# A change to a kernel

A Trainium2 kernel in raw Bass. Each change is traced through the code before it is run; then its result is given, and at the end why.

## The inputs

From the reference program:

~~~python
D_MODEL = 1024
BATCH = 1
SEQ = 256
DEPTH = 2
GDN_HEADS = 8
GDN_DK = 128
GDN_DV = 128
GDN_QK = GDN_HEADS * GDN_DK
GDN_WIDTH = GDN_HEADS * GDN_DV
GDN_CONV_CH = 2 * GDN_QK + GDN_WIDTH
CONV_WIDTH = 5
CHUNK = 64
DIFF_HEADS = 8
DIFF_DH = 64
DIFF_DV = 2 * DIFF_DH
DIFF_QK = DIFF_HEADS * 2 * DIFF_DH
DIFF_WIDTH = DIFF_HEADS * DIFF_DV
Q_BLOCK = 128
ROPE_THETA = 500000.0
ROPE_DIM = DIFF_DH // 4
EPS = 1e-6
_SEG = (GDN_QK, GDN_QK, GDN_WIDTH, 4 * GDN_HEADS, GDN_WIDTH,
        DIFF_QK, DIFF_QK, DIFF_WIDTH, DIFF_WIDTH, D_MODEL, D_MODEL)
N_IN = sum(_SEG)
SPLIT_IDX = tuple(sum(_SEG[:i + 1]) for i in range(len(_SEG) - 1))
DEPTH_2 = 1
MIX_WIDTH = D_MODEL
POOL_WIDTH = MIX_WIDTH // 2
POOL_WINDOWS = (2, 4, 8, 16)
N_POOL_GROUPS = len(POOL_WINDOWS)
POOL_GROUP_DIM = POOL_WIDTH // N_POOL_GROUPS
ATTN_WIDTH = MIX_WIDTH - POOL_WIDTH
HEAD_DIM = 64
N_ATTN_HEADS = ATTN_WIDTH // HEAD_DIM
DILATED_BRANCHES = ((128, 1), (512, 4), (2048, 16))
ATTN_BLOCK = 128
def setup_inputs(seed=0):
    out = dict(first_inputs(seed))
    for name, value in second_inputs(seed + 1).items():
        if name != "x":
            out[name + "_2"] = value
    return out
def setup_inputs(seed=0):
    import zlib
    import numpy as np
    out = dict(_drawn_inputs(seed))
    spreads = {}
    factors = {'diff_subln_w': 3.834,
     'b_router_2': 2.678,
     'b_gate_up_2': 8.0,
     'b_down_2': 8.0,
     'g_ple_2': 7.592}
    for name, (base, spread) in spreads.items():
        noise = np.random.default_rng([zlib.crc32(name.encode()), seed]).standard_normal(out[name].shape)
        drawn = base * np.exp(spread * noise) if base else spread * noise
        out[name] = __import__('jax').numpy.asarray(drawn.astype(out[name].dtype))
    for name, factor in factors.items():
        out[name] = (out[name] * factor).astype(out[name].dtype)
    return out
~~~

## The kernel

This version passes the check below. Parts that the changes do not touch are left out, as marked.

~~~python
import math
from contextlib import ExitStack
import numpy as np
import concourse.bass as bass
from concourse import mybir
F32 = mybir.dt.float32
I32 = mybir.dt.int32
ALU = mybir.AluOpType
ACT = mybir.ActivationFunctionType
AXX = mybir.AxisListType.X
P = 128
S = 256
NT = S // P
D = 1024
KC = D // P
DEPTH = 2
H = 8
PAIRS = 4
NB = 512
# ... lines 20 to 27 left out
GATES = Z_B + D
BASE = 16
LOW, TOP = 4, 3
EPS = 1e-6
NE = 32
# ... lines 33 to 39 stand in the diff
NEG = -1e30
DIFF_SCALE = 64 ** -0.5
C_ID, C_TRI, C_STRICT, C_IOTA, C_LVL = 0, 128, 384, 512, 640
# ... lines 43 to 46 left out
C_N = C_MISC + 12
V_NORM, V_MIX, V_FFN, V_PLE, V_FIN, V_POOL, V_N = 0, 16, 24, 32, 40, 48, 52
GRAM_UNITS = (1, 3, 4, 6)
# ... lines 50 to 55 stand in the diff
    c = np.zeros((P, C_N), np.float32)
    c[:, C_ID:C_ID + P] = j == i
# ... lines 58 to 77 left out
    band = np.zeros((S, 4, S), np.float32)
    for g, w in enumerate((2, 4, 8, 16)):
        for t in range(S):
            band[max(0, t - w + 1):t + 1, g, t] = np.float32(1.0) / np.float32(min(t + 1, w))
            band[t, g, t] -= 1.0
    q = np.arange(S)[:, None]
# ... lines 84 to 89 stand in the diff
        if dist < 0 or (dist > 128 and dist % 4):
            oh[32, m] = NEG
# ... lines 92 to 98 stand in the diff
        def sb(name, shape, dt=F32):
            return ctx.enter_context(nc.sbuf_tensor(name, shape, dt))
        sems = {}
        def s(name):
            if name not in sems:
# ... lines 104 to 111 stand in the diff
            return next(s(name) for name, signals in ONCE.items() if signal in signals)
        def await_once(eng, signal):
            for name, signals in ONCE.items():
                if signal in signals:
                    eng.wait_ge(s(name), signals.index(signal) + 1)
        class Steps:
# ... lines 118 to 121 left out
            def do(self, ins):
                self.n += 1
                ins.then_inc(self.sem, 1)
            def fence(self, but=0):
                self.eng.wait_ge(self.sem, self.base + self.n - but)
            def link(self, ins):
                self.do(ins)
                self.fence()
            def ended(self, n):
                assert self.n == n, (self.n, n)
        ds = bass.ds
# ... lines 133 to 140 left out
        ring = sb("ring", [P, RING * KC * NB])
        x = sb("x", [P, NT, D])
        hT = sb("hT", [P, KC, S])
        c_main = sb("c_main_sb", [P, C_N])
        ident = c_main[:, C_ID:C_ID + P]
        tri = c_main[:, C_TRI:C_TRI + 2 * P].rearrange("p (d j) -> p d j", d=2)
        strict = c_main[:, C_STRICT:C_STRICT + P]
        iota = c_main[:, C_IOTA:C_IOTA + P]
# ... lines 149 to 155 left out
        ones = sb("ones", [P, P])
        vec = sb("vec", [P, V_N])
        conv_wT = sb("conv_wT", [P, DEPTH * TAPS * CB])
        small = sb("small", [P, 64])
        eps, one1, ss, rstd = small[:, 0:1], small[:, 1:2], small[:, 4:6], small[:, 6:8]
# ... lines 161 to 176 left out
        rounds_i = sb("rounds_i", [P, 1], I32)
# ... lines 178 to 182 left out
        def view(at, n):
            return region[:, at:at + n]
# ... lines 185 to 191 left out
        ybT = view(2 * NT * D, KC * S).rearrange("p (k t) -> p k t", k=KC)
        mT = view(6144, KC * S).rearrange("p (k t) -> p k t", k=KC)
        W0 = 12384
        def wk(n, k=1):
            return view(W0 + int(n * NB), int(k * NB))
# ... lines 197 to 203 stand in the diff
        def qkv_unit(u):
            return conv_b[:, 2 * u:2 * u + 2, PAD:PAD + S]
# ... lines 206 to 230 left out
        T, V = units(T_f), units(V_f)
# ... lines 232 to 235 left out
        qs, oh = qsoh[:, 0:2, :], qsoh[:, 2:4, :]
# ... lines 237 to 243 left out
        band = view(6144, 2048).rearrange("p (t g c) -> p t g c", t=NT, g=4)
        mixT = view(8192, 2048).rearrange("p (k t) -> p k t", k=KC)
        pooledT = view(10240, 1024)
        count = view(11264, 512)
        wpool = view(11776, 512).rearrange("p (g c) -> p g c", g=4)
        bout = view(12288, 1024)
        bias2 = view(13312, 4096)
        qkT2 = view(17920, 512)
# ... lines 252 to 260 stand in the diff
        actT = view(6656, 512).rearrange("p (c h t) -> p c h t", c=4, h=2)
        CT, Pg = view(7168, 256).rearrange("p (t c) -> p t c", t=NT), view(7424, 256).rearrange("p (t c) -> p t c", t=NT)
        P1 = view(7680, 128).rearrange("p (t c) -> p t c", t=NT)
        wr = view(7872, 256).rearrange("p (k e) -> p k e", k=KC)
        def te(at):
            return view(at, NT * NE).rearrange("p (t e) -> p t e", t=NT)
        logits, m_gt, m_eq, msk, gates, pre0, pre1, ranks = (te(8128 + 64 * n) for n in range(8))
        top8 = view(8640, 16).rearrange("p (t e) -> p t e", t=NT)
        rt = view(8656, 16)
        gatesT = view(8672, 256)
# ... lines 271 to 283 stand in the diff
        LAYER_TILES, seen = [], [0] * SLOTS
        for pos in range(26):
            slot = pos % LAYER_SLOTS
            LAYER_TILES.append((slot, seen[slot]))
# ... lines 288 to 294 stand in the diff
            elif pos < 12:
                c = Q_B + (pos - 6) * NB
# ... lines 297 to 316 left out
        lay = "(k p) n -> p k n"
        @block.sync
        def _(sp):
            def load(dst, src, name, **kw):
                sp.dma_start(dst, src, **kw).then_inc(s(name), 16)
# ... lines 322 to 327 left out
            def gain_rows():
                for row, name in ((V_MIX, "g_mix_2"), (V_FFN, "g_ffn_2"), (V_PLE, "g_ple_2"), (V_FIN, "final_norm_w")):
                    src = a[name] if name != "final_norm_w" else a[name].rearrange("(l n) -> l n", l=1)
# ... lines 331 to 335 left out
            read = {}
            def load_tile(dst, src, slot, reader):
                if slot in read:
                    sp.wait_ge(s(read[slot][0]), read[slot][1])
                load(dst, src, f"w_in_slot{slot}")
                read[slot] = reader
            for l in range(DEPTH):
                for pos in range(26):
                    slot = LAYER_TILES[pos][0]
# ... lines 345 to 353 left out
                    if pos == 5:
                        sp.wait_ge(s("gpT_sb"), l + 1)
                        load(rows_scratch, gpT, "rows_stored")
                        sp.wait_ge(s("rows_stored"), 16 * (l + 1))
# ... lines 358 to 360 left out
                    if l == 0 and pos == 6:
                        sp.wait_ge(s("bias_rows"), H)
# ... lines 363 to 365 left out
            sp.wait_ge(s("z_gated"), 8 * DEPTH)
# ... lines 367 to 374 left out
            sp.wait_ge(s("x_added"), 4 * DEPTH)
            load(band, a["c_band"].rearrange("(t p) (g c) -> p t g c", p=P, g=4), "mix_in")
            load(count.rearrange("p (t c) -> p t c", t=NT), a["c_count"].rearrange("(t p) c -> p t c", p=P), "mix_in")
            load(wpool, a["w_pool_2"][0].rearrange("g p c -> p g c"), "mix_in")
            sp.wait_ge(s("bias_stored"), 32)
            sp.wait_ge(s("x_final"), NT)
# ... lines 381 to 438 stand in the diff
                    for kp in range(4):
                        for kk in range(2):
# ... lines 441 to 446 stand in the diff
                for k in range(n_k):
                    mm = pe.matmul(dst, lhs(k), w(k), start=(k == 0), stop=(k == n_k - 1))
                return mm
            def blk(ap):
                return lambda t, k: ap[:, t, k * P:(k + 1) * P]
            await_once(pe, "ones_set")
            pe.wait_ge(s("vec_in"), 16 * 2)
            pe.transpose(pb[0][:, 0:V_MIX], wk(0)[0:V_MIX, 0:P], ident[0:V_MIX, 0:V_MIX]).then_inc(once("vec_ps"), 1)
# ... lines 455 to 458 left out
            last.then_inc(once("taps_ps"), 1)
            for l in range(DEPTH):
# ... lines 461 to 467 left out
                if l == 0:
                    await_once(pe, "taps_sb")
# ... lines 470 to 709 left out
            def z2_part(i, parts):
                t, slot = i % 2, MIX_SLOTS[i // 2]
# ... lines 712 to 780 left out
            def mix_out(u, parts):
                t, g = divmod(u, 2)
                slot = MIX_SLOTS[4 + g]
                if parts[0] == 0:
                    await_once(pe, "pmixed")
                    if t == 0:
                        pe.wait_ge(s(f"w_in_slot{slot}"), 16 * LOADED[slot])
# ... lines 788 to 831 left out
            turned_out(3)
            mix_out(3, range(4, 7))
# ... lines 834 to 858 stand in the diff
                        mm = pe.matmul(pb[3][hf * 64:(hf + 1) * 64, :], P1[:, t, :], h2[:, t, hf * NB:(hf + 1) * NB],
                                       start=(t == 0), stop=(t == 1))
                mm.then_inc(s("gather_ps"), 1)
            def turn_gathered():
                for c in range(4):
                    mm = pe.transpose(pb[3][:, c * P:(c + 1) * P], Xs4[:, c // 2, c % 2, :], ident)
                mm.then_inc(s("XT_ps"), 1)
            def combine():
                for hf in range(2):
                    for t in range(NT):
# ... lines 869 to 903 stand in the diff
                mm.then_inc(s("CT_ps"), 1)
                pe.wait_ge(s("act"), i + 1)
                for c in range(4):
                    mm = pe.transpose(pb[0][:, c * P:(c + 1) * P], gm4[:, c, :], ident)
                mm.then_inc(s("actT_ps"), 1)
                pe.wait_ge(s("X_sb"), i + 2)
                turn_gathered()
# ... lines 911 to 941 stand in the diff
            in_layer = Steps(act, "act_layer_steps")
            in_head = Steps(act, "act_head_steps")
            in_merge = Steps(act, "act_merge_steps")
            def copies16(n, scale, bank=0):
                for j, kp in enumerate((0, 2)):
                    act.wait_ge(s("tr_ps"), 4 * n + kp + 1)
                    for kk in range(2):
                        k = 2 * kp + kk
                        dst, sc = scale(k)
                        last = act.activation(dst, pb[bank + kp][:, kk * S:(kk + 1) * S], ACT.Copy, scale=sc)
                    last.then_inc(s("tr_act"), 1)
# ... lines 953 to 959 left out
            def ss_rstd(steps):
                steps.link(act.activation(rstd, ss, ACT.Ln, bias=eps, scale=1.0 / D))
                act.activation(rstd, rstd, ACT.Exp, scale=-0.5).then_inc(s("rstd"), 1)
            def hT_with(at):
                return lambda k: (hT[:, k, :], vec[:, at(k)])
            for l in range(DEPTH):
                for off, n, src in ((R_ALOG, 16, a["a_log"][l:l + 1].rearrange("o d h -> o (d h)")),
# ... lines 967 to 969 left out
                    act.dma_start(rows[:, l * R_N + off:l * R_N + off + n], src.broadcast_to([P, n])).then_inc(s("rows_in"), 16)
            act.dma_start(c_main[:, C_MISC:C_N], a["c_main"][:, C_MISC:C_N]).then_inc(s("rows_in"), 16)
            act.dma_start(pos_i[:, :], a["positions"][0].rearrange("(t p) -> p t", p=P), allow_slow_non_contiguous=True).then_inc(s("rows_in"), 16)
            act.preload_act_table_set("natural_log_exp_and_others")
            await_once(act, "vec_ps")
            act.activation(vec[:, 0:V_MIX], pb[0][:, 0:V_MIX], ACT.Copy).then_inc(once("vec_sb"), 1)
            await_once(act, "taps_ps")
            act.activation(conv_wT[:, 0:TAPS * CB], pb[1][:, 0:TAPS * CB], ACT.Copy)
            act.activation(conv_wT[:, TAPS * CB:2 * TAPS * CB], pb[1][:, P:P + TAPS * CB], ACT.Copy).then_inc(once("taps_sb"), 1)
            await_once(act, "vec_sb")
# ... lines 980 to 984 left out
            await_once(act, "ones_set")
            for l in range(DEPTH):
# ... lines 987 to 1053 left out
                for u in range(12):
                    act.wait_ge(s("seg_ps"), l * 12 + u + 1)
                    dst = (qb, kb, vb)[u // 4]
                    act.activation(dst[:, u % 2, (u // 2 % 2) * NB:(u // 2 % 2 + 1) * NB], pb[u % 4][:, :], ACT.Copy,
                                   scale=rstd[:, u % 2:u % 2 + 1]).then_inc(s("seg_sb"), 1)
# ... lines 1059 to 1187 left out
            def pair_qk(i):
# ... lines 1189 to 1191 left out
                act.activation(qkT2, pb[4][:, :], ACT.Copy).then_inc(s("at_qkT"), 1)
# ... lines 1193 to 1205 left out
            def pair_oT(i):
                act.wait_ge(s("at_qkT_ps"), DEPTH * H + PAIRS + i + 1)
                act.activation(mixT[:, 4 + i, :], pb[4][:, 0:S], ACT.Copy).then_inc(s("at_qkT"), 1)
# ... lines 1209 to 1217 left out
            await_once(act, "pool_ps")
            act.activation(pooledT[:, 0:NB], pb[2][:, :], ACT.Copy)
            act.activation(pooledT[:, NB:2 * NB], pb[3][:, :], ACT.Copy).then_inc(once("pooled"), 1)
            await_once(act, "pmix_ps")
            for g in range(4):
                last = act.activation(mixT[:, g, :], pb[2 + g // 2][:, (g % 2) * S:(g % 2 + 1) * S], ACT.Copy,
                                      scale=vec[:, V_POOL + g:V_POOL + g + 1])
            last.then_inc(once("pmixed"), 1)
# ... lines 1226 to 1235 left out
            copies16(9, lambda k: (hT[:, k, :], vec[:, V_FFN + k:V_FFN + k + 1]))
            row_rstd(me, h2, "x_mixed")
            await_once(act, "top_neg")
# ... lines 1239 to 1246 stand in the diff
            def turned(n):
                act.wait_ge(s("XT_ps"), n)
# ... lines 1249 to 1280 stand in the diff
        @block.vector
        def _(dve):
            me = Steps(dve, "dve_steps")
# ... lines 1284 to 1288 left out
            def copies16(n, scale, bank=0):
                for kp in (1, 3):
                    dve.wait_ge(s("tr_ps"), 4 * n + kp + 1)
                    for kk in range(2):
                        dst, sc = scale(2 * kp + kk)
                        src = pb[bank + kp][:, kk * S:(kk + 1) * S]
                        last = dve.tensor_copy(dst, src) if sc is None else dve.tensor_scalar(dst, src, sc, None, ALU.mult)
                    last.then_inc(s("tr_dve"), 1)
            def normed(dst, n, row, signal):
                dve.wait_ge(s("rstd"), n)
                for t in range(NT):
                    dve.scalar_tensor_tensor(dst[:, t, :], x[:, t, :], rstd[:, t:t + 1], row, ALU.mult, ALU.mult).then_inc(s(signal), 1)
# ... lines 1301 to 1305 left out
            dve.tensor_scalar(ones[:, 0:1], ones[:, 0:1], 1.0, None, ALU.mult).then_inc(once("ones_set"), 1)
            await_once(dve, "ones_set")
            await_once(dve, "vec_sb")
            def angle_rows():
# ... lines 1310 to 1325 left out
                dve.tensor_scalar(sinb[:, :, :], sinb[:, :, :], 1.0, None, ALU.mult).then_inc(once("angles"), 1)
# ... lines 1327 to 1343 left out
            for l in range(DEPTH):
# ... lines 1345 to 1374 left out
                def conv_unit(u):
# ... lines 1376 to 1378 left out
                    for j in range(TAPS):
                        for m in range(2):
                            b = 2 * u + m
                            src, dst = conv_b[:, b, j:j + S], conv_o[u % 2][:, m * S:(m + 1) * S]
# ... lines 1383 to 1671 left out
                for u in range(4):
                    dve.wait_ge(s("xo_ps"), 4 * l + u + 1)
                    xs = x[:, u // 2, (u % 2) * NB:(u % 2 + 1) * NB]
# ... lines 1675 to 1727 left out
            for u in range(4):
                dve.wait_ge(s("xm_ps"), u + 1)
                xs = x[:, u // 2, (u % 2) * NB:(u % 2 + 1) * NB]
                dve.tensor_tensor(xs, xs, pb[MIX_BANKS[u]][:, :], ALU.add).then_inc(s("x_mixed"), 1)
            dve.wait_ge(s("x_mixed"), 4)
# ... lines 1733 to 1739 stand in the diff
            for t in range(NT):
                r2.do(dve.scalar_tensor_tensor(logits[:, t, :], pb[0][:, t * NE:(t + 1) * NE], rstd[:, t:t + 1], brow, ALU.mult, ALU.add))
            r2.fence()
# ... lines 1743 to 1745 left out
            dve.tensor_scalar(rt[:, 0:2].unsqueeze(2), top8[:, :, 0:1], -1.0, None, ALU.mult).then_inc(once("top_neg"), 1)
# ... lines 1747 to 1752 left out
            src, dst = m_eq, pre0
            for sh in (1, 2, 4, 8, 16):
                r2.do(dve.tensor_copy(dst[:, :, 0:sh], src[:, :, 0:sh]))
                r2.link(dve.tensor_tensor(dst[:, :, sh:NE], src[:, :, sh:NE], src[:, :, 0:NE - sh], ALU.add))
                src, dst = dst, (pre1 if dst is pre0 else pre0)
            for t in range(NT):
# ... lines 1759 to 1788 stand in the diff
            n_items = dve.snap(rounds * NE)
            NX = (ROUNDS + 1) * NE
            with dve.Fori(0, n_items) as i:
                in_moe.start(i * 2)
                dve.wait_ge(s("gather_ps"), i + 1)
                for t in range(NT):
                    ins = dve.tensor_scalar(Pg[:, t, :], iota, rkx_f[:, ds(i + t * NX, 1)], gx_f[:, ds(i + t * NX, 1)], ALU.is_equal, ALU.mult)
                ins.then_inc(s("onehot_g"), 1)
# ... lines 1797 to 1841 stand in the diff
        @block.gpsimd
        def _(pool):
            for l in range(DEPTH):
                hb = l * H
                pool.wait_ge(s("b_rows_in"), 16 * (l + 1))
                for n in range(H):
                    E4 = E_all[:, n].rearrange("p (d t) c -> p d t c", d=2)
                    pool.wait_ge(s("gd_ex"), hb + n + 1)
                    pool.tensor_tensor(E4, E4, tri.unsqueeze(2).broadcast_to([P, 2, NT, P]), ALU.mult).then_inc(s("gd_em"), 1)
# ... lines 1851 to 1853 left out
                for n in range(H):
                    pool.wait_ge(s("gd_kkd"), hb + n + 1)
                    for q in range(TOP):
                        if hb + n > 0:
                            pool.wait_ge(s("gd_v_ps"), (hb + n - 1) * TOP + q + 1)
                        pool.tensor_tensor(Lv[q].rearrange("p (d t) c -> p d t c", d=2),
                                           LT_all[:, n].rearrange("p (d t) c -> p d t c", d=2),
                                           lvl[:, q].unsqueeze(2).broadcast_to([P, 2, NT, P]), ALU.mult).then_inc(s("gd_lvl"), 1)
# ... lines 1862 to 1878 left out
~~~

## The check

Each version is built for the chip and then run in the instruction-level simulator with its race detector on. The run must end, and the outputs must be finite and agree with the reference within bounds. A version can fail by a data race, a semaphore race, a deadlock, NaN or inf, wrong values, a read of memory that it has not written, or a refusal by the build. The simulator fills memory that was never written with NaN and refuses most reads of bytes that still belong to an earlier tile.

## Change 1, to the kernel above

~~~diff
--- before.py
+++ after.py
@@ -33,7 +33,9 @@
 TOPK = 4
 CAP = 64
 ROUNDS = S // CAP
-SLOTS = 6
+SLOTS = 8
+SEQ = (4, 3, 2, 1, 6, 7, 0, 5)
+GROUP = 4
 RING = 5
 LAYER_SLOTS = 3
 ROPE_HALF = 8
@@ -50,6 +52,8 @@
 V_BANK = (0, 0, 1)
 GATE_BANKS = ((4, 6), (5, 7))
 MIX_BANKS = (2, 3, 5, 6)
+PLE_BANKS = (0, 1, 3, 2)
+PLE_UNITS = ((0, 0, 0, 512), (0, 1, 0, 512), (1, 0, 0, 512), (1, 1, 0, 256), (1, 1, 256, 256))
 def shape_constants():
     j = np.arange(P)[:, None]
     i = np.arange(P)[None, :]
@@ -84,6 +88,8 @@
     k = np.arange(S)[None, :]
     d = q - k
     count = ((d >= 0) & (d <= 128)).astype(np.float32) + ((d >= 0) & (d % 4 == 0)) + ((d >= 0) & (d % 16 == 0))
+    one_of = np.zeros((P, (ROUNDS + 1) * NE), np.float32)
+    one_of[np.arange(P)[:, None] % NE == np.arange((ROUNDS + 1) * NE)[None, :] % NE] = 1.0
     oh = np.zeros((33, 512), np.float32)
     for m in range(512):
         dist = 255 - m
@@ -92,7 +98,7 @@
             continue
         b = dist if dist < 16 else min(31, 16 + int(math.log(dist / 16) / math.log(2048 / 16) * 16))
         oh[b, m] = 1.0
-    return {"c_main": c, "c_band": band.reshape(S, 4 * S), "c_count": count.astype(np.float32), "c_bucket": oh}
+    return {"c_main": c, "c_band": band.reshape(S, 4 * S), "c_count": count.astype(np.float32), "c_bucket": oh, "c_one_of": one_of}
 def block_kernel(nc, a, out):
     ctx = ExitStack()
     with ctx:
@@ -104,8 +110,8 @@
                 sems[name] = ctx.enter_context(nc.semaphore(name))
             return sems[name]
         ONCE = {
-            "pe_once": ("vec_ps", "taps_ps", "gain_ps", "pool_ps", "pmix_ps", "logits_ps", "rank_ps", "gatesT_ps", "pT_ps"),
-            "act_once": ("vec_sb", "taps_sb", "lam_exp", "sincos", "gain_sb", "pooled", "pmixed", "gate_exp", "gatesT", "pT_sb"),
+            "pe_once": ("vec_ps", "taps_ps", "gain_ps", "pool_ps", "pmix_ps", "logits_ps", "rank_ps", "count_ps", "pT_ps", "gatesT_ps"),
+            "act_once": ("vec_sb", "taps_sb", "lam_exp", "sincos", "gain_sb", "pooled", "pmixed", "gate_exp", "pT_sb", "gatesT"),
             "dve_once": ("ones_set", "lam_sums", "angles", "mix_gain", "top_neg", "mask_sb", "gates_sb"),
         }
         def once(signal):
@@ -197,7 +203,7 @@
         def units(ap):
             return ap.rearrange("p (u c) -> p u c", c=P)
         def slot_mem(slot):
-            return ring[:, slot * KC * NB:(slot + 1) * KC * NB] if slot < RING else view(19552, KC * NB)
+            return ring[:, slot * KC * NB:(slot + 1) * KC * NB] if slot < RING else view((19552, 11360, 15456)[slot - RING], KC * NB)
         def slot_w(slot):
             return slot_mem(slot).rearrange("p (k n) -> p k n", k=KC)
         LT_all, E_all = (slot_mem(3 + n).rearrange("p (h u c) -> p h u c", h=H, u=4) for n in range(2))
@@ -252,9 +258,11 @@
         aT2 = units(view(18432, 1024))
         p2 = [view(4096 + n * 1024, 1024) for n in range(2)]
         h2 = view(0, 2048).rearrange("p (t c) -> p t c", t=NT)
-        bpad = view(2048, 1024)
+        ptok = view(2048, 512).rearrange("p (t c) -> p t c", t=NT)
+        pT = view(2560, 512).rearrange("p (k t) -> p k t", k=2)
         Xs = view(3072, 512)
         Xs4 = Xs.rearrange("p (q m k) -> p q k m", q=2, k=2)
+        one_of, chosen = view(3584, (ROUNDS + 1) * NE), view(3744, CAP)
         XT = view(4096, 512).rearrange("p (c h t) -> p c h t", c=4, h=2)
         gm, uc, sg, ysb = (view(4608 + n * NB, NB) for n in range(4))
         gm4 = gm.rearrange("p (m k) -> p k m", k=4)
@@ -271,13 +279,12 @@
         rkx = view(8928, 320).rearrange("p (t e) -> p t e", t=NT)
         gx = view(9248, 320).rearrange("p (t e) -> p t e", t=NT)
         rkx_f, gx_f = view(8928, 320), view(9248, 320)
-        brow = view(9568, 32)
-        b_down = view(9600, 1024)
+        brow = view(7808, 32)
+        biases = view(9600, 1024)
         grow = view(6144, 1024)
-        ptok = view(11648, 512).rearrange("p (t c) -> p t c", t=NT)
-        pT = view(12160, 512).rearrange("p (k t) -> p k t", k=2)
-        pl = [view(12672 + n * NB, NB) for n in range(4)]
-        xn3 = view(14720, 2048).rearrange("p (t c) -> p t c", t=NT)
+        pl = [view(3072 + n * NB, NB) for n in range(4)]
+        xn3 = view(0, 2048).rearrange("p (t c) -> p t c", t=NT)
+        grow_g = view(5120, 1024)
         grow_l = view(16768, 1024)
         pb = [ctx.enter_context(nc.psum_tensor(f"bank{n}", [P, NB], F32)) for n in range(8)]
         block = ctx.enter_context(nc.Block())
@@ -288,7 +295,7 @@
             seen[slot] += 1
         PER_LAYER = seen
         MIX_SLOTS = (4, 3, 2, 1, 0, 5)
-        LOADED = [DEPTH * n + 1 for n in PER_LAYER]
+        LOADED = [DEPTH * n + (k < 6) for k, n in enumerate(PER_LAYER)]
         def tile_src(l, pos):
             if pos < 6:
                 c = pos * NB
@@ -381,58 +388,62 @@
             for t in range(NT):
                 src = bass.AP(scratch.tensor, 255 - t * P, [[NB - 1, P], [P * NB, H], [1, S]])
                 load(bias2.rearrange("p (h t k) -> p h t k", h=H, t=NT)[:, :, t, :], src, "mix_in")
-            def bias_rows_in(row):
-                for g in range(2):
-                    load(bpad[32 * g:32 * g + 1, :], row[:, g * D:(g + 1) * D], "bias_in")
-            def expert(e, i, slots=range(6)):
-                for j in slots:
-                    if i is None and j in read:
-                        sp.wait_ge(s(read[j][0]), read[j][1])
-                    if j < 4:
-                        src = gate_up_src[ds(e * D + j * 256, 256), :].rearrange("(p k) n -> p (k n)", k=2)
-                    else:
-                        src = down_src[ds(e * D + (j - 4) * 512, 512), :].rearrange("(p k) n -> p (k n)", k=4)
-                    if i is not None:
-                        sp.wait_ge(s({3: "gate_up_ps", 5: "y_ps"}.get(j, f"w_used{j}")), i)
-                    load(slot_mem(j), src, f"w_in_slot{j}")
-                    if i is not None and j == 3:
-                        bias_rows_in(bgu[ds(e, 1), :])
             gate_up_src = a["w_gate_up_2"][0].rearrange("e d n -> (e d) n")
             down_src = a["w_down_2"][0].rearrange("e d n -> (e d) n")
-            bgu = a["b_gate_up_2"][0]
-            expert(0, None, (1, 2, 3, 4))
+            def expert_tile(T, e):
+                j, slot = T % 6, SEQ[T % 8]
+                if j < 4:
+                    src = gate_up_src[ds(e * D + j * 256, 256), :].rearrange("(p k) n -> p (k n)", k=2)
+                else:
+                    src = down_src[ds(e * D + (j - 4) * 512, 512), :].rearrange("(p k) n -> p (k n)", k=4)
+                load(slot_mem(slot), src, f"w_in_slot{slot}")
+            for T in range(4):
+                sp.wait_ge(s(read[SEQ[T]][0]), read[SEQ[T]][1])
+                expert_tile(T, 0)
             await_once(sp, "pooled")
+            load(wr, a["w_router_2"][0].rearrange("(k p) e -> p k e", p=P), "ffn_in")
+            load(brow, a["b_router_2"].broadcast_to([P, NE]), "ffn_in")
             load(grow, a["g_ffn_2"].broadcast_to([P, D]), "g_ffn_in")
             sp.wait_ge(s("x_mixed"), 4)
-            load(wr, a["w_router_2"][0].rearrange("(k p) e -> p k e", p=P), "ffn_in")
-            load(brow, a["b_router_2"].broadcast_to([P, NE]), "ffn_in")
-            load(b_down[0:NE, :], a["b_down_2"][0], "ffn_in")
-            expert(0, None, (0, 5))
+            expert_tile(4, 0)
+            load(biases[0:NE, :], a["b_down_2"][0], "bias_in")
+            for g in range(2):
+                load(biases[NE * (g + 1):NE * (g + 2), :], a["b_gate_up_2"][0, :, g * D:(g + 1) * D], "bias_in")
+            load(one_of, a["c_one_of"], "bias_in")
+            for T in range(5, 8):
+                expert_tile(T, T // 6)
             load(ptok, a["p_2"][0, 0].rearrange("(t p) c -> p t c", p=P), "ple_in")
-            load(grow_l, a["g_final_2"].rearrange("(o n) -> o n", o=1).broadcast_to([P, D]), "ple_in")
-            bias_rows_in(bgu[0:1, :])
+            for T in range(8, 6 * GROUP):
+                sp.wait_ge(s("tile_used"), T + 1)
+                expert_tile(T, T // 6)
             sp.wait_ge(s("rounds_known"), 1)
             rounds = sp.value_load(rounds_i[0:1, 0:1], min_val=1, max_val=ROUNDS)
+            n_groups = sp.snap(rounds * (NE // GROUP))
+            with sp.Fori(1, n_groups) as r:
+                e = sp.snap(r % (NE // GROUP))
+                for T in range(6 * GROUP):
+                    sp.wait_ge(s("tile_used"), r * (6 * GROUP) + (T + 1))
+                    expert_tile(T, e * GROUP + T // 6)
             n_items = sp.snap(rounds * NE)
-            with sp.Fori(1, n_items) as i:
-                e = sp.snap(i % NE)
-                expert(e, i)
+            sp.wait_ge(s("tile_used"), n_items * 6 + 1)
+            load(slot_mem(SEQ[0])[:, 0:2048].rearrange("p (k n) -> p k n", k=2), a["w_ple_proj_2"][0].rearrange(lay, p=P), f"w_in_slot{SEQ[0]}")
             for n in range(2):
-                sp.wait_ge(s(f"w_used{n}"), n_items)
-                load(slot_w(n), a["w_ple_gate_2"][0, :, n * NB:(n + 1) * NB].rearrange(lay, p=P), f"w_in_slot{n}")
-            sp.wait_ge(s("w_used2"), n_items)
-            load(slot_mem(2)[:, 0:2048].rearrange("p (k n) -> p k n", k=2), a["w_ple_proj_2"][0].rearrange(lay, p=P), "w_in_slot2")
-            for t in range(NT):
-                sp.wait_ge(s("y_final"), t + 1)
-                load(out[0][t * P:(t + 1) * P, :], x[:, t, :], "stored")
-            sp.wait_ge(s("stored"), 16 * NT)
+                sp.wait_ge(s("tile_used"), n_items * 6 + (2 + n))
+                load(slot_w(SEQ[1 + n]), a["w_ple_gate_2"][0, :, n * NB:(n + 1) * NB].rearrange(lay, p=P), f"w_in_slot{SEQ[1 + n]}")
+            sp.wait_ge(s("y_sb"), n_items)
+            load(grow_g, a["g_final_2"].rearrange("(o n) -> o n", o=1).broadcast_to([P, D]), "ple_in")
+            for u in range(4):
+                t, g = divmod(u, 2)
+                sp.wait_ge(s("y_final"), u + 1)
+                load(out[0][t * P:(t + 1) * P, g * NB:(g + 1) * NB], x[:, t, g * NB:(g + 1) * NB], "stored")
+            sp.wait_ge(s("stored"), 16 * 4)
         @block.tensor
         def _(pe):
             def w_wait(l, pos):
                 slot, k = LAYER_TILES[pos]
                 pe.wait_ge(s(f"w_in_slot{slot}"), 16 * (l * PER_LAYER[slot] + k + 1))
                 return slot_w(slot)
-            def transpose16(src, n, ready=None, bank=0):
+            def transpose16(src, n, ready=None, bank=0, between=None):
                 for t in range(NT):
                     if ready:
                         pe.wait_ge(s(ready[0]), ready[1] + t * ready[2])
@@ -441,6 +452,8 @@
                             last = pe.transpose(pb[bank + kp][:, (2 * kk + t) * P:(2 * kk + t + 1) * P], src(t, 2 * kp + kk), ident)
                         if t == NT - 1:
                             last.then_inc(s("tr_ps"), 1)
+                if between:
+                    between()
                 pe.wait_ge(s("tr_act"), 2 * (n + 1))
                 pe.wait_ge(s("tr_dve"), 2 * (n + 1))
             def product(dst, lhs, w, n_k=KC):
@@ -834,25 +847,16 @@
             for u in range(4):
                 mix_out(u, range(7, 8))
             transpose16(blk(x), 9, ("x_mixed", 2, 2))
-            pe.wait_ge(s("ffn_in"), 16 * 3)
+            pe.wait_ge(s("ffn_in"), 16 * 2)
             for t in range(NT):
                 mm = product(pb[0][:, t * NE:(t + 1) * NE], lambda k: hT[:, k, t * P:(t + 1) * P], lambda k: wr[:, k, :])
             mm.then_inc(once("logits_ps"), 1)
             await_once(pe, "mask_sb")
-            pe.matmul(pb[1][:, 0:NE], strict, msk[:, 0, :], start=True, stop=True)
+            pe.matmul(pb[1][:, 0:NE], strict, msk[:, 0, :], start=True, stop=True).then_inc(s("tile_used"), len(SEQ))
             pe.matmul(pb[1][:, NE:2 * NE], strict, msk[:, 1, :], start=True, stop=False)
-            pe.matmul(pb[1][:, NE:2 * NE], ones[:, :], msk[:, 0, :], start=False, stop=True)
-            pe.matmul(pb[1][:, 2 * NE:3 * NE], ones[:, :], msk[:, 0, :], start=True, stop=False)
-            pe.matmul(pb[1][:, 2 * NE:3 * NE], ones[:, :], msk[:, 1, :], start=False, stop=True).then_inc(once("rank_ps"), 1)
-            await_once(pe, "gates_sb")
-            for t in range(NT):
-                mm = pe.transpose(pb[2][0:NE, t * P:(t + 1) * P], gates[:, t, :], ident)
-            mm.then_inc(once("gatesT_ps"), 1)
-            await_once(pe, "gatesT")
-            for t in range(NT):
-                for g in range(2):
-                    pe.matmul(pb[4 + 2 * t + g][:, :], gatesT[0:NE, t * P:(t + 1) * P], b_down[0:NE, g * NB:(g + 1) * NB],
-                              start=True, stop=False, skip_group_check=True)
+            pe.matmul(pb[1][:, NE:2 * NE], ones[:, :], msk[:, 0, :], start=False, stop=True).then_inc(once("rank_ps"), 1)
+            pe.matmul(pb[0][:, 2 * NE:3 * NE], ones[:, :], msk[:, 0, :], start=True, stop=False)
+            pe.matmul(pb[0][:, 2 * NE:3 * NE], ones[:, :], msk[:, 1, :], start=False, stop=True).then_inc(once("count_ps"), 1)
             def gather():
                 for t in range(NT):
                     for hf in range(2):
@@ -869,35 +873,48 @@
                         mm = pe.matmul(pb[4 + 2 * t + hf][:, :], CT[hf * 64:(hf + 1) * 64, t, :], ysb[hf * 64:(hf + 1) * 64, :],
                                        start=False, stop=False, skip_group_check=True)
                 mm.then_inc(s("combined"), 1)
-            pe.wait_ge(s("onehot"), 1)
-            pe.wait_ge(s("h2_sb"), NT)
-            gather()
-            pe.wait_ge(s("X_sb"), 1)
-            turn_gathered()
-            pe.wait_ge(s("rounds_known"), 1)
-            rounds = pe.value_load(rounds_i[0:1, 0:1], min_val=1, max_val=ROUNDS)
-            n_items = pe.snap(rounds * NE)
-            with pe.Fori(0, n_items) as i:
+            def down_biases():
+                await_once(pe, "gates_sb")
+                await_once(pe, "pT_sb")
+                for t in range(NT):
+                    mm = pe.transpose(pb[2][0:NE, t * P:(t + 1) * P], gates[:, t, :], ident)
+                mm.then_inc(once("gatesT_ps"), 1)
+                await_once(pe, "gatesT")
+                for t in range(NT):
+                    for g in range(2):
+                        pe.matmul(pb[4 + 2 * t + g][:, :], gatesT[0:NE, t * P:(t + 1) * P], biases[0:NE, g * NB:(g + 1) * NB],
+                                  start=True, stop=False, skip_group_check=True)
+            def expert(r, q):
+                i = r * GROUP + q
+                first = isinstance(r, int) and i == 0
+                def weights(j):
+                    T = 6 * q + j
+                    slot = SEQ[T % 8]
+                    pe.wait_ge(s(f"w_in_slot{slot}"), 16 * (LOADED[slot] + 1 + T // 8 + r * (6 * GROUP // 8)))
+                    return slot_mem(slot)
                 pe.wait_ge(s("XT_sb"), i + 1)
-                pe.wait_ge(s("y_sb"), i + 1)
-                pe.wait_ge(s("bias_in"), 32 * (i + 1))
+                pe.wait_ge(s("chosen"), i + 1)
                 for hf in range(2):
                     for g in range(2):
-                        pe.matmul(pb[g][hf * 64:(hf + 1) * 64, :], ones[32 * g:32 * g + 1, 0:64],
-                                  bpad[32 * g:32 * g + 1, hf * NB:(hf + 1) * NB], start=True, stop=False)
+                        rows_of = slice(NE * (g + 1), NE * (g + 2))
+                        pe.matmul(pb[g][hf * 64:(hf + 1) * 64, :], chosen[rows_of, :], biases[rows_of, hf * NB:(hf + 1) * NB],
+                                  start=True, stop=False)
                 for j in range(4):
-                    pe.wait_ge(s(f"w_in_slot{j}"), 16 * (LOADED[j] + 1 + i))
-                    wj = slot_mem(j).rearrange("p (k n) -> p k n", k=2)
+                    wj = weights(j).rearrange("p (k n) -> p k n", k=2)
                     for kk in range(2):
                         for g in range(2):
                             for hf in range(2):
                                 c = g * D + hf * NB
                                 mm = pe.matmul(pb[g][hf * 64:(hf + 1) * 64, :], XT[:, 2 * (j % 2) + kk, j // 2, :], wj[:, kk, c:c + NB],
                                                start=False, stop=(j == 3 and kk == 1))
-                    mm.then_inc(s("gate_up_ps" if j == 3 else f"w_used{j}"), 1)
+                    mm.then_inc(s("tile_used"), 1)
                 pe.wait_ge(s("onehot"), i + 2)
                 gather()
-                combine()
+                if first:
+                    down_biases()
+                else:
+                    pe.wait_ge(s("y_sb"), i)
+                    combine()
                 pe.wait_ge(s("onehot_g"), i + 1)
                 for t in range(NT):
                     mm = pe.transpose(pb[2][:, t * P:(t + 1) * P], Pg[:, t, :], ident)
@@ -911,31 +928,54 @@
                 pe.wait_ge(s("CT_sb"), i + 1)
                 pe.wait_ge(s("actT_sb"), i + 1)
                 for j in range(2):
-                    pe.wait_ge(s(f"w_in_slot{4 + j}"), 16 * (LOADED[4 + j] + 1 + i))
-                    wj = slot_mem(4 + j).rearrange("p (k n) -> p k n", k=4)
+                    wj = weights(4 + j).rearrange("p (k n) -> p k n", k=4)
                     for c in range(4):
                         for hf in range(2):
                             mm = pe.matmul(pb[2][hf * 64:(hf + 1) * 64, :], actT[:, c, j, :], wj[:, c, hf * NB:(hf + 1) * NB],
                                            start=(j == 0 and c == 0), stop=(j == 1 and c == 3))
-                    mm.then_inc(s("y_ps" if j == 1 else "w_used4"), 1)
-            pe.wait_ge(s("y_sb"), n_items + 1)
-            combine()
-            pe.wait_ge(s("ple_in"), 16 * 2)
+                    mm.then_inc(s("tile_used"), 1)
+            pe.wait_ge(s("onehot"), 1)
+            pe.wait_ge(s("h2_sb"), NT)
+            gather()
+            pe.wait_ge(s("ple_in"), 16)
             for t in range(NT):
                 for k in range(2):
-                    mm = pe.transpose(pb[3][:, k * S + t * P:k * S + (t + 1) * P], ptok[:, t, k * P:(k + 1) * P], ident)
+                    mm = pe.transpose(pb[2][:, k * S + t * P:k * S + (t + 1) * P], ptok[:, t, k * P:(k + 1) * P], ident)
             mm.then_inc(once("pT_ps"), 1)
-            await_once(pe, "pT_sb")
-            transpose16(blk(x), 10, ("x_moe", 2, 2))
-            pe.wait_ge(s("w_in_slot2"), 16 * (LOADED[2] + 1 + n_items))
-            wp = slot_mem(2)[:, 0:2048].rearrange("p (k n) -> p k n", k=2)
-            for t in range(NT):
-                for g in range(2):
-                    if t == 0:
-                        pe.wait_ge(s(f"w_in_slot{g}"), 16 * (LOADED[g] + 1 + n_items))
-                    product(pb[2 * g + t][:, :], lambda k: hT[:, k, t * P:(t + 1) * P], lambda k: slot_w(g)[:, k, :]).then_inc(s("ple_ps"), 1)
-                    product(pb[4 + 2 * g + t][:, :], lambda k: pT[:, k, t * P:(t + 1) * P],
-                            lambda k: wp[:, k, g * NB:(g + 1) * NB], 2).then_inc(s("ple_ps"), 1)
+            pe.wait_ge(s("X_sb"), 1)
+            turn_gathered()
+            for q in range(GROUP):
+                expert(0, q)
+            pe.wait_ge(s("rounds_known"), 1)
+            rounds = pe.value_load(rounds_i[0:1, 0:1], min_val=1, max_val=ROUNDS)
+            n_groups = pe.snap(rounds * (NE // GROUP))
+            with pe.Fori(1, n_groups) as r:
+                for q in range(GROUP):
+                    expert(r, q)
+            n_items = pe.snap(rounds * NE)
+            per_slot = pe.snap(rounds * (6 * NE // 8))
+            def ple_weights(n):
+                pe.wait_ge(s(f"w_in_slot{SEQ[n]}"), 16 * (LOADED[SEQ[n]] + 1 + per_slot))
+            wp = slot_mem(SEQ[0])[:, 0:2048].rearrange("p (k n) -> p k n", k=2)
+            def ple_rows(u):
+                t, g = divmod(u, 2)
+                product(pb[PLE_BANKS[u]][:, :], lambda k: pT[:, k, t * P:(t + 1) * P],
+                        lambda k: wp[:, k, g * NB:(g + 1) * NB], 2).then_inc(s("ple_ps"), 1)
+            ple_weights(0)
+            ple_rows(0)
+            pe.wait_ge(s("y_sb"), n_items)
+            combine()
+            ple_rows(1)
+            ple_rows(2)
+            pe.wait_ge(s("x_moe"), 4)
+            transpose16(blk(x), 10, None, 4, lambda: ple_rows(3))
+            for u, (t, g, c, n) in enumerate(PLE_UNITS):
+                if u < 2:
+                    ple_weights(1 + g)
+                if u >= 4:
+                    pe.wait_ge(s("ple_low"), u - 3)
+                product(pb[4 + u % 4][:, 0:n], lambda k: hT[:, k, t * P:(t + 1) * P],
+                        lambda k: slot_w(SEQ[1 + g])[:, k, c:c + n]).then_inc(s("ple_ps"), 1)
         @block.scalar
         def _(act):
             me = Steps(act, "act_steps")
@@ -1239,8 +1279,6 @@
             for t in range(NT):
                 last = act.activation(gates[:, t, :], logits[:, t, :], ACT.Exp, bias=rt[:, t:t + 1])
             last.then_inc(once("gate_exp"), 1)
-            await_once(act, "gatesT_ps")
-            act.activation(gatesT[0:NE, :], pb[2][0:NE, 0:2 * P], ACT.Copy).then_inc(once("gatesT"), 1)
             def gathered(n):
                 act.wait_ge(s("gather_ps"), n)
                 act.activation(Xs, pb[3][:, :], ACT.Copy).then_inc(s("X_sb"), 1)
@@ -1249,32 +1287,43 @@
                 act.activation(XT, pb[3][:, :].rearrange("p (c h t) -> p c h t", c=4, h=2), ACT.Copy).then_inc(s("XT_sb"), 1)
             act.preload_act_table_set("sigmoid_and_others")
             gathered(1)
+            await_once(act, "pT_ps")
+            act.activation(pT, pb[2][:, :].rearrange("p (k t) -> p k t", k=2), ACT.Copy).then_inc(once("pT_sb"), 1)
             turned(1)
+            def sigmoids(i):
+                act.wait_ge(s("g_clamped"), i + 1)
+                act.activation(sg, gm, ACT.Sigmoid, scale=1.702).then_inc(s("sig"), 1)
+            def results(i):
+                act.wait_ge(s("tile_used"), i * 6 + (8 + 6))
+                act.activation(ysb, pb[2][:, :], ACT.Copy).then_inc(s("y_sb"), 1)
+            sigmoids(0)
+            gathered(2)
+            await_once(act, "gatesT_ps")
+            act.activation(gatesT[0:NE, :], pb[2][0:NE, 0:2 * P], ACT.Copy).then_inc(once("gatesT"), 1)
+            turned(2)
+            results(0)
             act.wait_ge(s("rounds_known"), 1)
             rounds = act.value_load(rounds_i[0:1, 0:1], min_val=1, max_val=ROUNDS)
             n_items = act.snap(rounds * NE)
-            with act.Fori(0, n_items) as i:
-                act.wait_ge(s("g_clamped"), i + 1)
-                act.activation(sg, gm, ACT.Sigmoid, scale=1.702).then_inc(s("sig"), 1)
+            with act.Fori(1, n_items) as i:
+                sigmoids(i)
                 gathered(i + 2)
                 turned(i + 2)
-                act.wait_ge(s("y_ps"), i + 1)
-                act.activation(ysb, pb[2][:, :], ACT.Copy).then_inc(s("y_sb"), 1)
+                results(i)
             act.preload_act_table_set("natural_log_exp_and_others")
-            await_once(act, "pT_ps")
-            act.activation(pT, pb[3][:, :].rearrange("p (k t) -> p k t", k=2), ACT.Copy).then_inc(once("pT_sb"), 1)
-            copies16(10, lambda k: (hT[:, k, :], vec[:, V_PLE + k:V_PLE + k + 1]))
+            copies16(10, lambda k: (hT[:, k, :], vec[:, V_PLE + k:V_PLE + k + 1]), 4)
             row_rstd(me, xn3, "x_moe")
             def last_rstd(t):
-                act.wait_ge(s("x_ple"), 2 * (t + 1))
+                act.wait_ge(s("x_ple"), (2, 5)[t])
                 me.link(act.activation(xn3[:, t, :], x[:, t, :], ACT.Square, accum_out=ss[:, t:t + 1]))
                 me.link(act.activation(rstd[:, t:t + 1], ss[:, t:t + 1], ACT.Ln, bias=eps, scale=1.0 / D))
                 act.activation(rstd[:, t:t + 1], rstd[:, t:t + 1], ACT.Exp, scale=-0.5).then_inc(s("rstd"), 1)
-            for u in range(4):
+            for u, (t, g, c, n) in enumerate(PLE_UNITS):
+                p_u = pl[2 * t + g][:, c:c + n]
                 act.wait_ge(s("ple_low"), u + 1)
-                me.link(act.activation(pl[u], pl[u], ACT.Exp, scale=-1.0))
-                me.link(act.activation(pl[u], pl[u], ACT.Ln, bias=one1))
-                act.activation(pl[u], pl[u], ACT.Exp, scale=-1.0).then_inc(s("ple_exp"), 1)
+                me.link(act.activation(p_u, p_u, ACT.Exp, scale=-1.0))
+                me.link(act.activation(p_u, p_u, ACT.Ln, bias=one1))
+                act.activation(p_u, p_u, ACT.Exp, scale=-1.0).then_inc(s("ple_exp"), 1)
                 if u == 2:
                     last_rstd(0)
             last_rstd(1)
@@ -1733,7 +1782,8 @@
             dve.wait_ge(s("g_ffn_in"), 16)
             copies16(9, lambda k: (hT[:, k, :], vec[:, V_FFN + k:V_FFN + k + 1]))
             dve.memset(CT, 0.0)
-            dve.wait_ge(s("ffn_in"), 16 * 3)
+            normed(h2, DEPTH + 2, grow, "h2_sb")
+            dve.wait_ge(s("ffn_in"), 16 * 2)
             r2 = Steps(dve, "dve_router_steps")
             await_once(dve, "logits_ps")
             dve.wait_ge(s("rstd"), DEPTH + 2)
@@ -1759,30 +1809,33 @@
                 r2.do(dve.scalar_tensor_tensor(msk[:, t, :], src[:, t, :], rt[:, 4 + t:5 + t], m_eq[:, t, :], ALU.is_le, ALU.mult))
             r2.fence()
             dve.tensor_tensor(msk, msk, m_gt, ALU.add).then_inc(once("mask_sb"), 1)
-            normed(h2, DEPTH + 2, grow, "h2_sb")
-            dve.wait_ge(s("h2_sb"), NT)
-            dve.memset(ysb, 0.0).then_inc(s("y_sb"), 1)
             await_once(dve, "mask_sb")
             await_once(dve, "gate_exp")
             r2.link(dve.tensor_tensor(gates, gates, msk, ALU.mult))
             r2.link(dve.tensor_reduce(rt[:, 6:8], gates, AXX, ALU.add))
             r2.link(dve.reciprocal(rt[:, 8:10], rt[:, 6:8]))
+            await_once(dve, "rank_ps")
+            r2.link(dve.scalar_tensor_tensor(ranks, pb[1][:, 0:2 * NE].rearrange("p (t e) -> p t e", t=NT), 1.0, msk, ALU.add, ALU.mult))
+            r2.link(dve.tensor_scalar(rkx[:, :, 0:NE], ranks, -1.0, None, ALU.add))
+            for t in range(NT):
+                ins = dve.tensor_scalar(P1[:, t, :], iota[:, 0:CAP], rkx[:, t, 0:1], None, ALU.is_equal)
+            ins.then_inc(s("onehot"), 1)
             for t in range(NT):
                 ins = dve.tensor_scalar(gates[:, t, :], gates[:, t, :], rt[:, 8 + t:9 + t], None, ALU.mult)
             ins.then_inc(once("gates_sb"), 1)
-            await_once(dve, "rank_ps")
-            r2.link(dve.scalar_tensor_tensor(ranks, pb[1][:, 0:2 * NE].rearrange("p (t e) -> p t e", t=NT), 1.0, msk, ALU.add, ALU.mult))
+            dve.wait_ge(s("bias_in"), 16 * 4)
+            dve.tensor_scalar(chosen, ones[:, 0:CAP], one_of[:, 0:1], None, ALU.mult).then_inc(s("chosen"), 1)
             await_once(dve, "gates_sb")
             for r in range(ROUNDS + 1):
-                r2.do(dve.tensor_scalar(rkx[:, :, r * NE:(r + 1) * NE], ranks, -1.0 - CAP * r, None, ALU.add))
+                if r > 0:
+                    r2.do(dve.tensor_scalar(rkx[:, :, r * NE:(r + 1) * NE], ranks, -1.0 - CAP * r, None, ALU.add))
                 r2.do(dve.tensor_copy(gx[:, :, r * NE:(r + 1) * NE], gates))
-            r2.link(dve.tensor_reduce(rt[:, 10:11], pb[1][:, 2 * NE:3 * NE], AXX, ALU.max))
+            r2.fence()
+            await_once(dve, "count_ps")
+            r2.link(dve.tensor_reduce(rt[:, 10:11], pb[0][:, 2 * NE:3 * NE], AXX, ALU.max))
             r2.link(dve.tensor_scalar(rt[:, 11:12], rt[:, 10:11], float(CAP), 1.0, ALU.is_gt, ALU.add))
             for r in range(2, ROUNDS):
                 r2.link(dve.scalar_tensor_tensor(rt[:, 11:12], rt[:, 10:11], float(CAP * r), rt[:, 11:12], ALU.is_gt, ALU.add))
-            for t in range(NT):
-                ins = dve.tensor_scalar(P1[:, t, :], iota[:, 0:CAP], rkx[:, t, 0:1], None, ALU.is_equal)
-            ins.then_inc(s("onehot"), 1)
             dve.tensor_copy(rounds_i[:, :], rt[:, 11:12]).then_inc(s("rounds_known"), 1)
             dve.wait_ge(s("rounds_known"), 1)
             rounds = dve.value_load(rounds_i[0:1, 0:1], min_val=1, max_val=ROUNDS)
@@ -1797,45 +1850,46 @@
                 for t in range(NT):
                     ins = dve.tensor_scalar(P1[:, t, :], iota[:, 0:CAP], rkx_f[:, ds(i + (t * NX + 1), 1)], None, ALU.is_equal)
                 ins.then_inc(s("onehot"), 1)
-                dve.wait_ge(s("gate_up_ps"), i + 1)
+                dve.wait_ge(s("tile_used"), i * 6 + (8 + 4))
                 dve.tensor_scalar(gm, pb[0][:, :], 7.0, None, ALU.min).then_inc(s("g_clamped"), 1)
                 in_moe.link(dve.tensor_scalar(uc, pb[1][:, :], 7.0, -7.0, ALU.min, ALU.max))
                 dve.wait_ge(s("g_clamped"), i + 1)
                 in_moe.link(dve.scalar_tensor_tensor(uc, uc, 1.0, gm, ALU.add, ALU.mult))
                 dve.wait_ge(s("sig"), i + 1)
                 dve.tensor_tensor(gm, uc, sg, ALU.mult).then_inc(s("act"), 1)
+                dve.tensor_scalar(chosen, ones[:, 0:CAP], one_of[:, ds(i + 1, 1)], None, ALU.mult).then_inc(s("chosen"), 1)
                 dve.wait_ge(s("CT_ps"), i + 1)
                 dve.tensor_copy(CT, pb[2][:, 0:2 * P].rearrange("p (t c) -> p t c", t=NT)).then_inc(s("CT_sb"), 1)
                 dve.wait_ge(s("actT_ps"), i + 1)
                 dve.tensor_copy(actT, pb[0][:, :].rearrange("p (c h t) -> p c h t", c=4, h=2)).then_inc(s("actT_sb"), 1)
                 in_moe.ended(2)
-            dve.wait_ge(s("combined"), n_items + 1)
+            dve.wait_ge(s("combined"), n_items)
             for u in range(4):
                 xs = x[:, u // 2, (u % 2) * NB:(u % 2 + 1) * NB]
                 dve.tensor_tensor(xs, xs, pb[4 + u][:, :], ALU.add).then_inc(s("x_moe"), 1)
             dve.wait_ge(s("x_moe"), 4)
-            copies16(10, lambda k: (hT[:, k, :], vec[:, V_PLE + k:V_PLE + k + 1]))
-            r3 = r2
+            copies16(10, lambda k: (hT[:, k, :], vec[:, V_PLE + k:V_PLE + k + 1]), 4)
             def gate_low(u):
-                dve.wait_ge(s("ple_ps"), 2 * u + 1)
-                t = u // 2
-                dve.tensor_scalar(pl[u], pb[t + 2 * (u % 2)][:, :], rstd[:, t:t + 1], -40.0, ALU.mult, ALU.max).then_inc(s("ple_low"), 1)
+                t, g, c, n = PLE_UNITS[u]
+                dve.wait_ge(s("ple_ps"), 4 + u + 1)
+                dve.tensor_scalar(pl[2 * t + g][:, c:c + n], pb[4 + u % 4][:, 0:n], rstd[:, t:t + 1], -40.0, ALU.mult, ALU.max).then_inc(s("ple_low"), 1)
             def last_norm(t):
-                dve.wait_ge(s("x_ple"), 2 * (t + 1))
+                dve.wait_ge(s("x_ple"), (2, 5)[t])
                 dve.wait_ge(s("rstd"), DEPTH + 4 + t)
-                dve.scalar_tensor_tensor(x[:, t, :], x[:, t, :], rstd[:, t:t + 1], grow_l, ALU.mult, ALU.mult).then_inc(s("y_final"), 1)
+                for g in range(2):
+                    xs = x[:, t, g * NB:(g + 1) * NB]
+                    dve.scalar_tensor_tensor(xs, xs, rstd[:, t:t + 1], grow_g[:, g * NB:(g + 1) * NB], ALU.mult, ALU.mult).then_inc(s("y_final"), 1)
             dve.wait_ge(s("ple_in"), 16 * 2)
             dve.wait_ge(s("rstd"), DEPTH + 3)
             gate_low(0)
-            for u in range(4):
-                t, g = divmod(u, 2)
-                if u < 3:
+            for u, (t, g, c, n) in enumerate(PLE_UNITS):
+                if u + 1 < len(PLE_UNITS):
                     gate_low(u + 1)
+                p_u = pl[2 * t + g][:, c:c + n]
                 dve.wait_ge(s("ple_exp"), u + 1)
-                dve.wait_ge(s("ple_ps"), 2 * u + 2)
-                r3.link(dve.tensor_tensor(pl[u], pl[u], pb[4 + t + 2 * g][:, :], ALU.mult))
-                xs = x[:, t, g * NB:(g + 1) * NB]
-                dve.tensor_tensor(xs, xs, pl[u], ALU.add).then_inc(s("x_ple"), 1)
+                r2.link(dve.tensor_tensor(p_u, p_u, pb[PLE_BANKS[2 * t + g]][:, c:c + n], ALU.mult))
+                xs = x[:, t, g * NB + c:g * NB + c + n]
+                dve.tensor_tensor(xs, xs, p_u, ALU.add).then_inc(s("x_ple"), 1)
                 if u == 2:
                     last_norm(0)
             last_norm(1)
~~~

### Trace

1. Hunks in order.
- Constants: `SLOTS` 6→8, `SEQ`, `GROUP`, `PLE_BANKS`, `PLE_UNITS`; new input table `c_one_of`, [128, 160].
- `ONCE`: `count_ps` added; `pT_ps`/`gatesT_ps` and `pT_sb`/`gatesT` change order.
- Memory: slots 6 and 7 at region 11360 and 15456; `ptok`, `pT`, `one_of`, `chosen`, `brow`, `biases`, `pl`, `xn3`, `grow_g` placed or moved.
- `LOADED` counts for slots 6 and 7.
- SP: `expert_tile` stream gated by `tile_used`; `ffn_in` 32, `bias_in` 64; later PLE loads; stores by quarter.
- PE: `between` in `transpose16`; token counts go from `pb[1]` to `pb[0]`; `down_biases`; four experts peeled before `rounds_known`; PLE banks.
- ACT: `pT` copy early, item 0 peeled, PLE units.
- DVE: h2 normed early, first one-hot and `chosen` early, count reduce late, PLE units.

2. Slot memory. Slot 6 is 11360..15456, slot 7 is 15456..19552, slot 5 starts at 19552, so they abut. They cover `bout` (12288), `bias2` (13312..17408), `qkT2` and `aT2` (to 19456). The first load there is T=4, after `sp.wait_ge(s("x_mixed"), 4)`. DVE raises `x_mixed` after `xm_ps`, which follows the output products on PE. T=6 (slot 0) and T=7 (slot 5) lose their `read[...]` wait, but the same `x_mixed` wait covers the last reads in `mix_out`. Closed on the printed lines.

3. Small buffers. `P1` is 7680..7808, `brow` 7808..7840, `wr` 7872..8128. `wr` and `brow` now load after `pooled`, over band words whose PE reads precede `pool_ps`; `mixT` begins at 8192. `one_of` is 3584..3744, `chosen` 3744..3808, clear of `XT` at 4096. `biases` is 9600..10624, below slot 6, and loads after `x_mixed` 4, when `mixT` (8192..10240) is dead. `ysb` (6144) lies on `grow`, but its first write now waits for `tile_used` 14, after PE passed `h2_sb`. No overlap is live.

4. Tile counting. The first rank matmul adds `len(SEQ)` = 8, and each tile then adds 1. Tile T reuses the slot of T-8, whose use brings the count to 8+(T-8)+1 = T+1, as SP waits. T=8: 9. With r=1, T=0: 25, tile 16 used. Item i: DVE waits 6i+12 (four gate/up tiles), ACT waits 6i+14 (six tiles); both agree.
The Trainium skill's overview page speaks of compute semaphores incrementing by 1, and this matmul adds 8. Whether the builder refuses that is not shown by any line; it remains a small risk.

5. Weight waits. q=0, j=0, r=0: slot 4, `16 * (LOADED[4] + 1)`, the first MoE load there. q=3, j=5: T=23, T//8=2, slot `SEQ[7]`=5, third load. Each group is 24 tiles, 3 per slot, so `r * 3` is right. After all rounds, 192·rounds/8 = 24·rounds loads per slot, equal to `per_slot`; PLE tiles land on `SEQ[0..2]` with waits 6n+1..6n+3. Slots 6 and 7 start from LOADED 0. Correct.

6. Biases through `chosen`. `one_of[:, e]` is 1 at partitions e, 32+e, 64+e and 96+e. Rows 32..63 of `biases` hold the gate half and 64..95 the up half, so the K=32 products pick expert e. The last column read is `i + 1` = 128 at most, inside 160. DVE rewrites `chosen` for i+1 after `tile_used` 6i+12, past the bias matmuls of i. Counts: initial 1, then i+2, against PE's `i + 1`. Correct.

7. Is `pb[0]` free when PE starts expert 0? The counts are now written there:
`pe.matmul(pb[0][:, 2 * NE:3 * NE], ones[:, :], msk[:, 1, :], start=False, stop=True).then_inc(once("count_ps"), 1)`.
The only reader is DVE:
`await_once(dve, "count_ps")`, then `dve.tensor_reduce(rt[:, 10:11], pb[0][:, 2 * NE:3 * NE], AXX, ALU.max)`.
DVE order around it: ranks read from `pb[1]`; `P1` with `onehot` 1; gates scaled with `gates_sb`; wait `bias_in` 64; `chosen` 1; `await_once(dve, "gates_sb")`; rkx/gx copies for r = 0..4; fence; then the reduce. The reduce stands after the `chosen` increment.
PE order: `onehot` 1, `h2_sb`, gather into `pb[3]`, pT transposes into `pb[2]`, `X_sb` 1, `turn_gathered` into `pb[3]`, then `expert(0, 0)`: wait `XT_sb` ≥ 1, wait `chosen` ≥ 1, and at once a `start=True` matmul to `pb[0][0:64, :]`, all 512 columns, then `pb[0][64:128, :]`. Columns 64..95 are overwritten.

8. Could another wait order the reduce first? `XT_sb` 1 comes from ACT `turned(1)`, which rests on `XT_ps`, `X_sb`, `gather_ps`, `pT_ps`; none rests on DVE work past `onehot`. `chosen` 1 covers DVE work only up to the `chosen` write. `gates_sb` sits before it too. `count_ps` orders PE's count write before the read, the other direction. `rounds_known`, which would cover the reduce, is waited on by PE only after `for q in range(GROUP)`. The old code waited on it before the loop; the peeling removed that cover. In the first expert the weight waits come after the bias matmuls and concern DMA only. Nothing orders the DVE read of `pb[0]` with the PE write.

9. Timing makes it reachable: after `chosen`, DVE still has nine small copies and scalings plus a fence before its read, while PE with `XT` ready needs only `chosen`. If `XT` is late, the order may fall well, but no semaphore says so. The Trainium skill's PSUM page adds that a TensorE write against a VectorE read of one bank and quadrant at once raises `PSUM_COLLISION`; a write that lands first spoils the round count.

10. The same question for `pb[1]`: its ranks read is linked before `onehot` 1, so PE's expert is ordered behind it. For `pb[2]`: gates transposes await `pT_sb`, Pg transposes follow `gatesT`, y is read before PE passes `y_sb` ≥ i in the next item. For `pb[4..7]`: `down_biases` starts them at item 0; combines number (n-1)+1 = n, matching `combined` ≥ n_items.

11. Deadlock around item 0? PE needs `onehot` 2 for its second gather; DVE gives it in loop trip 0 after `gather_ps` 1, with no need of PE's expert. ACT `sigmoids(0)`, `gathered(2)`, `gatesT`, `turned(2)`, `results(0)` follows PE's order. SP's T=8..23 waits follow tile use, and `rounds_known` comes independently. No cycle.

12. PLE tail. `ple_rows` go to banks 0, 1, 3 and 2 after their last readers (`actT_sb`, then `y_sb`). Transposes into 4..7 wait `x_moe` 4. The fifth unit reuses `pb[4]` after `ple_low` 1. `ple_ps` is 4 before the gate products, matching `4 + u + 1`. `grow_g` overlays `uc`/`sg` after `y_sb` n_items. Clean.

13. Weighing: the missing order between the DVE reduce over `pb[0][:, 64:96]` and expert 0's bias matmuls exists on every schedule, and comes before any output is formed. The increment of 8 is only a possible refusal. The forecast is a data race on PSUM bank 0.

Verdict before the run: it fails with a data race (chance of passing: 5 in 100).

### Result

The version failed with a data race.

~~~text
PsumBankConflict: PSUM bank conflict (core 0): PE WRITE(bank0) and the earlier DVE READ(bank0) both use PSUM bank 0, partitions 0-31, and nothing orders them: the earlier instruction is DVE instruction #1518 and engine PE is only synchronized with DVE instructions through #1508.
Prior Instruction I-8782 : DVE TensorReduce wait:S[pe_once]>=8 out=[dt.float32@region_set+8666:[[23648, 128], [1, 1]]] in=[dt.float32@bank0_set+64:[[512, 128], [1, 32]]] op=AluOpType.max axis=AxisListType.X  update:S[dve_router_steps]++1
Current Instruction I-3863 :  PE Matmult wait:S[chosen]>=1 out=[dt.float32@bank0_set:[[512, 64], [1, 512]]] in=[dt.float32@region_set+766336:[[23648, 32], [1, 512]], dt.float32@region_set+760480:[[23648, 32], [1, 64]]] start_tensor_calc=True stop_tensor_calc=False tile_size=(32, 64) tile_position=(32, 0) 
~~~

## Trying a fix

Step 8 found it: DVE #1518, the `TensorReduce` of bank 0 at offset 64 that waits `pe_once` ≥ 8, follows the `chosen` signal, while the PE `Matmult` needs only `chosen` ≥ 1, which covers DVE through #1508. The reduce has to finish before `chosen` is raised.

~~~diff
--- before.py
+++ after.py
@@ -1824,4 +1824,6 @@
                 ins = dve.tensor_scalar(gates[:, t, :], gates[:, t, :], rt[:, 8 + t:9 + t], None, ALU.mult)
             ins.then_inc(once("gates_sb"), 1)
+            await_once(dve, "count_ps")
+            r2.link(dve.tensor_reduce(rt[:, 10:11], pb[0][:, 2 * NE:3 * NE], AXX, ALU.max))
             dve.wait_ge(s("bias_in"), 16 * 4)
             dve.tensor_scalar(chosen, ones[:, 0:CAP], one_of[:, 0:1], None, ALU.mult).then_inc(s("chosen"), 1)
@@ -1832,6 +1834,4 @@
                 r2.do(dve.tensor_copy(gx[:, :, r * NE:(r + 1) * NE], gates))
             r2.fence()
-            await_once(dve, "count_ps")
-            r2.link(dve.tensor_reduce(rt[:, 10:11], pb[0][:, 2 * NE:3 * NE], AXX, ALU.max))
             r2.link(dve.tensor_scalar(rt[:, 11:12], rt[:, 10:11], float(CAP), 1.0, ALU.is_gt, ALU.add))
             for r in range(2, ROUNDS):
~~~

The linked reduce now ends before DVE raises `chosen`, so the wait of expert 0 covers the read of bank 0. PE raises `count_ps` after `mask_sb` alone, so the earlier wait closes no cycle. The number of `r2` steps is unchanged, and `rt[:, 10:11]` keeps its value until the round arithmetic. The remaining risk is a second fault in the peeled experts or the rearranged tail, which the first stop hid; the printed waits there appear to hold. Chance of passing: 82 in 100.

The patched version passed the check.

The pass confirms that the reduce, placed before `chosen`, orders the read of bank 0 and closes no cycle; the patched version was not run on a chip. The patch cures the fault and keeps the peeling and the counts in `pb[0]`. It gives up the overlap of that reduce with expert 0's first bias products. PE could instead wait for `rounds_known` before `expert(0, 0)`, which would also hold it behind the gx and rkx writes.

## Why change 1 failed

The rule comes from the message and the Trainium skill's PSUM page: accesses of two engines to one bank and quadrant need an order, even where their columns differ. Before the change, PE waited for `rounds_known`, which follows the reduce, ahead of its loop, so no expert could write a bank whose counts were still unread. A chip is exposed too: overlap raises `PSUM_COLLISION`, and an early matmul overwrites the counts that set the rounds. How often it would strike is not run.

The trace in hindsight. The forecast before the run was right. Steps 7 and 8 decided it, and step 9's nine DVE instructions agree with the message. Step 4's doubt about `then_inc(s("tile_used"), len(SEQ))` is settled for the build and simulator, since the patched version keeps it; its behaviour on a chip is not run. The slot, bias, deadlock and PLE checks of steps 2 to 6 and 10 to 12 agree with the pass of the patched version, which changes only where DVE waits for `count_ps` and reduces. No second fault was named. Step 2 says too much with "Closed on the printed lines": slots 6 and 7 also cover part of `count` and all of `wpool` and `grow_l`, and the reads of `count`, `wpool`, `grow_l`, `bias2`, `bout`, `qkT2` and `aT2` stand in left-out lines, so for these it rests on the pass.

To carry over. When loop trips are peeled ahead of a semaphore wait, list every access that this wait also ordered, and check that each one that conflicts with an access of the peeled trips is still ordered without it; in PSUM, conflicts between two engines go by bank and quadrant. Check this above all where the same change moves a result into one of those banks.
